# A change to a kernel

A Trainium2 kernel in Tile. Each change is traced through the code before it is run; then its result is given, and at the end why.

## The reference

~~~python
import jax, jax.numpy as jnp
from jax import lax
import numpy as np
D_MODEL = 1024
BATCH = 1
SEQ = 2048
DEPTH = 1
HEAD_DIM = 64
ATTN_WIDTH = 3 * D_MODEL // 4
N_ATTN_HEADS = ATTN_WIDTH // HEAD_DIM
CONV_WIDTH = D_MODEL - ATTN_WIDTH
MIX_WIDTH = ATTN_WIDTH + CONV_WIDTH
IN_WIDTH = 4 * ATTN_WIDTH + 4 * CONV_WIDTH
CONV_K = 3
DILATED_PATTERNS = ((128, 1), (512, 4), (2048, 16))
BLOCK = 128
ROPE_THETA = 10000.0
NORM_EPS = 1e-6
kernel_name = "hybrid_dilated_attn_shortconv_layer"
def rmsnorm(x, g):
    xf = x.astype(jnp.float32)
    y = xf * lax.rsqrt(jnp.mean(xf * xf, axis=-1, keepdims=True) + NORM_EPS)
    return (y * g.astype(jnp.float32)).astype(x.dtype)
def rope(t, pos):
    half = t.shape[-1] // 2
    inv_freq = ROPE_THETA ** (-jnp.arange(half, dtype=jnp.float32) * 2.0 / t.shape[-1])
    ang = pos.astype(jnp.float32)[:, None] * inv_freq[None, :]
    cos = jnp.cos(ang)[None, :, None, :]
    sin = jnp.sin(ang)[None, :, None, :]
    tf = t.astype(jnp.float32)
    t1, t2 = tf[..., :half], tf[..., half:]
    out = jnp.concatenate([t1 * cos - t2 * sin, t2 * cos + t1 * sin], axis=-1)
    return out.astype(t.dtype)
def banded_window_attn(q, k, v, window_keys):
    N, L, H, hd = q.shape
    Lp = -(-L // BLOCK) * BLOCK
    padw = ((0, 0), (0, Lp - L), (0, 0), (0, 0))
    q, k, v = jnp.pad(q, padw), jnp.pad(k, padw), jnp.pad(v, padw)
    nb = Lp // BLOCK
    qb = q.reshape(N, nb, BLOCK, H, hd)
    kb = k.reshape(N, nb, BLOCK, H, hd)
    vb = v.reshape(N, nb, BLOCK, H, hd)
    shift = ((0, 0), (1, 0), (0, 0), (0, 0), (0, 0))
    kk = jnp.concatenate([jnp.pad(kb, shift)[:, :-1], kb], axis=2)
    vv = jnp.concatenate([jnp.pad(vb, shift)[:, :-1], vb], axis=2)
    s = jnp.einsum('nbqhd,nbkhd->nbhqk', qb, kk).astype(jnp.float32) * (hd ** -0.5)
    qi = jnp.arange(BLOCK)[:, None]
    kj = jnp.arange(2 * BLOCK)[None, :]
    dist = qi + BLOCK - kj
    key_abs = jnp.arange(nb)[:, None, None] * BLOCK + kj[None] - BLOCK
    valid = (dist >= 0)[None] & (dist <= window_keys)[None] & (key_abs >= 0)
    s = jnp.where(valid[None, :, None], s, -jnp.inf)
    m = jnp.max(s, axis=-1, keepdims=True)
    p = jnp.exp(s - m)
    den = jnp.sum(p, axis=-1, keepdims=True)
    lse = (m + jnp.log(den))[..., 0]
    o = jnp.einsum('nbhqk,nbkhd->nbqhd', (p / den).astype(v.dtype), vv)
    o = o.reshape(N, Lp, H, hd)[:, :L]
    lse = lse.transpose(0, 1, 3, 2).reshape(N, Lp, H)[:, :L]
    return o, lse
def dilated_window_attn(q, k, v, window, dilation):
    B, S, H, hd = q.shape
    L = S // dilation
    def to_res(t):
        return t.reshape(B, L, dilation, H, hd).transpose(0, 2, 1, 3, 4).reshape(B * dilation, L, H, hd)
    o, lse = banded_window_attn(to_res(q), to_res(k), to_res(v), window // dilation)
    o = o.reshape(B, dilation, L, H, hd).transpose(0, 2, 1, 3, 4).reshape(B, S, H, hd)
    lse = lse.reshape(B, dilation, L, H).transpose(0, 2, 1, 3).reshape(B, S, H)
    return o, lse
def causal_depthwise_conv(u, w):
    S = u.shape[1]
    up = jnp.pad(u, ((0, 0), (CONV_K - 1, 0), (0, 0)))
    y = up[:, 0:S] * w[0]
    for j in range(1, CONV_K):
        y = y + up[:, j:j + S] * w[j]
    return y
def setup_inputs(seed: int = 0) -> dict:
    key = jax.random.key(seed)
    ks = jax.random.split(key, 6)
    x = jax.random.normal(ks[0], (BATCH, SEQ, D_MODEL), jnp.float32)
    norm_pre_g = 1.0 + 0.01 * jax.random.normal(ks[1], (D_MODEL,), jnp.float32)
    w_in = jax.random.normal(ks[2], (D_MODEL, IN_WIDTH), jnp.float32) * D_MODEL ** -0.5
    conv_w = jax.random.normal(ks[3], (CONV_K, CONV_WIDTH), jnp.float32) * CONV_K ** -0.5
    w_out = jax.random.normal(ks[4], (MIX_WIDTH, D_MODEL), jnp.float32) * MIX_WIDTH ** -0.5
    norm_post_g = 1.0 + 0.01 * jax.random.normal(ks[5], (D_MODEL,), jnp.float32)
    return {"x": x, "norm_pre_g": norm_pre_g, "w_in": w_in, "conv_w": conv_w,
            "w_out": w_out, "norm_post_g": norm_post_g}
def reference(x, norm_pre_g, w_in, conv_w, w_out, norm_post_g):
    B, S, _ = x.shape
    pos = jnp.arange(S)
    for _layer in range(DEPTH):
        h = rmsnorm(x, norm_pre_g)
        z = jnp.einsum('bsd,de->bse', h, w_in)
        A, C = ATTN_WIDTH, CONV_WIDTH
        cuts = np.cumsum([A, A, A, A, C, C, C])
        q, k, v, g_attn, c_h, c_b, c_c, g_conv = jnp.split(z, cuts, axis=-1)
        q = rope(q.reshape(B, S, N_ATTN_HEADS, HEAD_DIM), pos)
        k = rope(k.reshape(B, S, N_ATTN_HEADS, HEAD_DIM), pos)
        v = v.reshape(B, S, N_ATTN_HEADS, HEAD_DIM)
        outs, lses = [], []
        for window, dilation in DILATED_PATTERNS:
            o_i, lse_i = dilated_window_attn(q, k, v, window, dilation)
            outs.append(o_i)
            lses.append(lse_i)
        mix_w = jax.nn.softmax(jnp.stack(lses, axis=0), axis=0)
        o = jnp.sum(mix_w[..., None] * jnp.stack(outs, axis=0).astype(jnp.float32), axis=0)
        attn_out = o.astype(x.dtype).reshape(B, S, ATTN_WIDTH) * jax.nn.silu(g_attn)
        conv_out = c_b * causal_depthwise_conv(c_c * c_h, conv_w.astype(x.dtype))
        conv_out = conv_out * jax.nn.silu(g_conv)
        mixed = jnp.concatenate([attn_out, conv_out], axis=-1)
        y = jnp.einsum('bse,ed->bsd', mixed, w_out)
        x = x + rmsnorm(y, norm_post_g)
    return x
_drawn_inputs = setup_inputs
def setup_inputs(seed=0):
    import zlib
    import numpy as np
    out = dict(_drawn_inputs(seed))
    spreads = {}
    factors = {'norm_pre_g': 3.561, 'norm_post_g': 7.66}
    for name, (base, spread) in spreads.items():
        noise = np.random.default_rng([zlib.crc32(name.encode()), seed]).standard_normal(out[name].shape)
        drawn = base * np.exp(spread * noise) if base else spread * noise
        out[name] = __import__('jax').numpy.asarray(drawn.astype(out[name].dtype))
    for name, factor in factors.items():
        out[name] = (out[name] * factor).astype(out[name].dtype)
    return out
~~~

## The kernel

This version passes the check below. Parts that the changes do not touch are left out, as marked.

~~~python
import heapq
from contextlib import ExitStack
import numpy as np
import concourse.bass as bass
import concourse.tile as tile
from concourse import mybir
from concourse._compat import with_exitstack
F32 = mybir.dt.float32
F32R = mybir.dt.float32r
I32 = mybir.dt.int32
AF = mybir.ActivationFunctionType
ALU = mybir.AluOpType
PSUM = bass.MemoryType.PSUM
DRAM = bass.MemoryType.DRAM
S, D, C = 2048, 1024, 512
KT = D // 128
NB = S // C
HD = 64
NEG = -1.0e30
EPS = 1e-6
def _constants():
# ... lines 22 to 26 left out
    rope = np.empty((NB, 128, 2, C), np.float32)
    cs = np.concatenate([cos, cos, cos, cos], 0).reshape(128, NB, C)
# ... lines 29 to 45 left out
    ident = np.eye(128, dtype=np.float32)
    return rope, np.ascontiguousarray(
        np.concatenate([ident, prev1, cur1, far, far, prev4, diag4], 1).astype(np.float32))
class Slot:
    __slots__ = ("ap", "free")
    def __init__(self, ap=None):
        self.ap, self.free = ap, 0.0
class Ring(list):
    def __init__(self, slots, ordered=True, eng="ACT"):
        super().__init__(slots)
        self.ordered, self.eng, self.made, self.given = ordered, eng, 0, 0
    def __add__(self, other):
        return Ring(list(self) + list(other), self.ordered)
class Tok:
    __slots__ = ("ring", "slot", "left", "end", "hist", "n")
    def __init__(self, ring):
        self.ring, self.slot, self.left, self.end, self.hist = ring, None, 0, 0.0, {}
        self.n = ring.made
        ring.made += 1
    @property
    def ap(self):
        return self.slot.ap
class Op:
    __slots__ = ("eng", "dur", "prio", "fn", "deps", "toks", "start", "end", "land", "wait", "outs", "ready", "n", "mode")
class Plan:
# ... lines 71 to 103 left out
    def add(self, eng, dur, prio, fn, r=(), w=(), after=(), land=6.0, mode=0):
        op = Op()
        op.eng, op.dur, op.prio, op.fn, op.toks = eng, dur, prio, fn, []
        op.start = op.end = None
        op.land = land if eng == "DMA" and dur else 0.0
        op.n, op.mode = len(self.ops), mode
        deps = set(after)
        for k in r:
            self._access(op, k, False, deps)
        for k in w:
            self._access(op, k, True, deps)
        deps.discard(op)
        op.deps = deps
        op.outs = []
        op.wait = len(deps)
        op.ready = 0.0
        for d in deps:
            d.outs.append(op)
        self.ops.append(op)
        return op
    def schedule(self):
# ... lines 125 to 134 left out
        while done < len(self.ops):
# ... lines 136 to 143 left out
            while again:
                again = False
                for e in engines:
# ... lines 147 to 149 left out
                    for kept in ((True, False) if mode[e] else (False,)):
                        skipped = []
                        while cand[e]:
# ... lines 153 to 157 left out
                            skipped.append(item)
# ... lines 159 to 173 left out
                    for k in o.toks:
                        k.left -= 1
                        k.end = max(k.end, o.end + self.lag(e, k.ring.eng))
# ... lines 177 to 179 left out
                    for q in o.outs:
                        q.ready = max(q.ready, o.end + self.lag(e, q.eng))
                        q.wait -= 1
                        if not q.wait:
                            heapq.heappush(cand[q.eng], (q.prio, q.n, q))
                            heapq.heappush(events, q.ready)
        return t
    def _take(self, op, t):
        got = []
        for k in op.toks:
            if k.slot is None:
                s = self._slot(k, t)
                if s is None:
                    for k, free in got:
                        k.slot.free, k.slot = free, None
                        k.ring.given -= 1
                    return False
                got.append((k, s.free))
                s.free, k.slot = float("inf"), s
                k.ring.given += 1
        return True
    @staticmethod
    def _slot(tok, t):
        best = None
        if tok.ring.ordered and tok.n != tok.ring.given:
            return None
        for s in tok.ring:
            if s.free <= t and (best is None or s.free < best.free):
                best = s
        return best
    def emit(self):
        for o in sorted(self.ops, key=lambda o: (o.start, o.n)):
            o.fn()
def mmt(n):
    return max(0.109, n / 2400.0 + 0.013)
def actt(n, psum=False, ptr=False):
    return n / 1200.0 + (0.05 if psum else 0.093) + (0.093 if ptr else 0.0)
HALF = 0.12
def dvet(n):
    return n / 960.0 + 0.067
def poolt(n):
    return n * 0.00239 + 0.25
# ... lines 222 to 228 stand in the diff
    vec, act, pool = nc.vector, nc.scalar, nc.gpsimd
    ctx.enter_context(tc.manual_schedule())
    pl = Plan()
    add = pl.add
    def f(ap):
        return ap.bitcast(F32)
    cp = ctx.enter_context(tc.tile_pool(name="const", bufs=1))
    dram = ctx.enter_context(tc.tile_pool(name="dram", bufs=1, space=DRAM))
    psum = ctx.enter_context(tc.tile_pool(name="psum", bufs=1, space=PSUM))
    def ring(pool_, name, n, shape, dt=F32, eng="ACT"):
        return Ring([Slot(pool_.tile(shape, dt, name=f"{name}{i}")) for i in range(n)], name != "st",
                    "PE" if pool_ is psum else eng)
    cst = cp.tile([128, 7 * 128], F32, name="cst")
# ... lines 242 to 249 stand in the diff
    e_d = [dram.tile([4, 32, 4, 4], F32, name=f"ed{i}") for i in range(2)]
    a_d = [dram.tile([32, 4, 128], F32, name=f"ad{i}") for i in range(2)]
    z_r = ring(psum, "z", 3, [128, C])
    st_r = ring(psum, "st", 5, [128, C])
    zc_r = Ring(list(z_r) + list(st_r)[:1], False, "PE")
    xp_r = ring(cp, "xt", 9, [128, 2, C], F32R, "STREAM")
# ... lines 256 to 265 stand in the diff
    ap_ = attn.enter_context(tc.tile_pool(name="attn", bufs=1))
    KK = [ap_.tile([128, 4, NB * 128], F32R, name=f"kk{i}") for i in range(2)]
    q_r = ring(ap_, "q", 1, [128, 2, C], F32R)
    q1_r = ring(ap_, "q1", 1, [128, 2, C], F32R)
    v2_r = ring(ap_, "v2", 5, [128, 4, 4, 64], F32R)
    v1_r = ring(ap_, "v1", 3, [128, 4, 256], F32R)
# ... lines 272 to 290 stand in the diff
        vec.tensor_scalar(t.bitcast(I32), a.bitcast(I32), 1, None, op0=ALU.logical_shift_right)
        vec.tensor_scalar(y.bitcast(I32), t.bitcast(I32), -1.0, float(0x5F3759DF), op0=ALU.mult, op1=ALU.add)
        for _ in range(3):
            vec.tensor_tensor(t, y, y, op=ALU.mult)
            vec.scalar_tensor_tensor(t, t, -0.5, a, op0=ALU.mult, op1=ALU.mult)
            vec.scalar_tensor_tensor(y, t, 1.5, y, op0=ALU.add, op1=ALU.mult)
    def rsqrt_root(s):
        a, y, t = s[:, 1:2], s[:, 2:3], s[:, 3:4]
        vec.reciprocal(y, t)
        vec.scalar_tensor_tensor(t, y, y, a, op0=ALU.mult, op1=ALU.mult)
        vec.tensor_scalar(t, t, -0.5, 1.5, op0=ALU.mult, op1=ALU.add)
        vec.tensor_tensor(y, y, t, op=ALU.mult)
        return y
    URG = -1.0e5
    W = {}
    def weights_in(grp, i):
        pr = (4 * grp - 1) * 100 + 50 + 6 * i if grp else -150 + 5 * i
        raw, w = Tok(raw_r), Tok(wp_r)
        if grp in (0, 7):
            W[grp, i] = w
            add("DMA", dmat(256), pr, lambda: nc.sync.dma_start(raw.ap, w_in[i, :, grp, :]), w=[raw])
        else:
            j, k = divmod(i, 4)
            W[grp, j, k] = w
            add("DMA", dmat(256), pr, lambda: nc.sync.dma_start(
                raw.ap.rearrange("p (k c) -> p k c", k=2),
                w_in[2 * k:2 * k + 2, :, grp, j * 256:(j + 1) * 256].rearrange("k p c -> p k c")), w=[raw])
# ... lines 318 to 376 stand in the diff
        u, up, last = Tok(u_r), U.get(i), Tok(last_r)
        U[i] = last
        if b == 0:
# ... lines 380 to 403 stand in the diff
        pe, pr = URG + n * 100, n * 100 + 60
        u = p * NB + b
        w = 128 * (b + 1)
        sl = slice(b * 128, (b + 1) * 128)
# ... lines 408 to 415 stand in the diff
            add("ACT", actt(C, True), pe + j, lambda s=s, z=zs[j], j=j: act.activation(
                s.ap, z.ap, AF.Copy, scale=-0.125 if j else 1.0), r=[zs[j]], w=[s])
            for a in (0, 32, 64, 96):
                add("DMA", 0.5, pe + j, lambda s=s, r=r, a=a: nc.sync.dma_start(r.ap[a:a + 32], s.ap[a ^ 32:(a ^ 32) + 32]),
# ... lines 420 to 427 stand in the diff
            for (o, a, t, i, al), e in zip(steps, engines):
                eng, dur = (vec, dvet(C)) if e == "DVE" else (pool, poolt(C))
                add(e, dur, pr, lambda o=o, a=a, i=i, eng=eng: eng.tensor_tensor(o.ap, a.ap, cs.ap[:, i], op=ALU.mult),
                    r=[cs], w=[o])
            e = engines[2]
            eng, dur = (vec, dvet(C)) if e == "DVE" else (pool, poolt(C))
            add(e, dur, pr, lambda: eng.tensor_tensor(s.ap, s.ap, r.ap, op=ALU.add), r=[r], w=[s])
            return s
        k = rotate("k", ("DVE", "DVE", "DVE"))
        key = ("kk", b)
        add("ACT", actt(C) + HALF, pr, lambda: act.copy(KK[0][:, :, sl], by_r(k.ap)), r=[k], w=[key + (0,)])
        add("DVE", dvet(C) + HALF, pr, lambda: vec.tensor_tensor(
            KK[1][:, :, sl], by_r(k.ap), f(KK[0][:, :, sl]), op=ALU.subtract), r=[k, key + (0,)], w=[key + (1,)])
        q = rotate("q", ("POOL", "DVE", "POOL"))
        Q, Q1 = Tok(q_r), Tok(q1_r)
        add("ACT", actt(C) + HALF, pr, lambda: act.copy(Q.ap[:, 0], q.ap), r=[q], w=[(Q, 0)])
        add("DVE", dvet(C) + HALF, pr, lambda: vec.tensor_tensor(Q.ap[:, 1], q.ap, f(Q.ap[:, 0]), op=ALU.subtract),
            r=[q, (Q, 0)], w=[(Q, 1)])
        for l in range(2):
            add("POOL", poolt(C) / 2, pr, lambda l=l: pool.tensor_copy(
# ... lines 448 to 450 left out
        ps, v2, v1 = Tok(st_r), Tok(v2_r), Tok(v1_r)
        V2[u], V1[u] = v2, v1
        def vt():
            for r in range(4):
                nc.tensor.transpose(ps.ap[:, r * 128:(r + 1) * 128], vz.ap[:, r * 128:(r + 1) * 128], ident)
        add("PE", 0.44, pr, vt, r=[vz, "cst"], w=[ps, (v2, "hold")])
        def src():
            return ps.ap.rearrange("p (r h d) -> p r h d", r=4, h=2)
        add("ACT", actt(C, True), pr + URG, lambda: act.copy(v2.ap[:, :, 0:4:3, :], src()), r=[ps], w=[(v2, 0)])
        for h in range(2):
            add("DVE", dvet(256), pr + URG, lambda h=h: vec.tensor_tensor(
                v2.ap[:, :, 1 + h, :], src()[:, :, h, :], f(v2.ap[:, :, 3 * h, :]), op=ALU.subtract),
                r=[ps, (v2, 0)], w=[(v2, 1 + h)])
        d, dk = v_d[u % 2], ("vd", u % 2)
        for g in range(4):
            add("DMA", 0.5, pr, lambda g=g: nc.sync.dma_start(
                d[g].rearrange("(r j) c -> j r c", r=4), f(v2.ap[32 * g:32 * g + 32]).rearrange("j r k d -> j r (k d)")),
                r=[v2], w=[dk + (g,)], land=3.8)
        add("DMA", dmat(512), pr, lambda: nc.sync.dma_start(f(v1.ap), d.rearrange("g i c -> i g c")),
            r=[dk + (g,) for g in range(4)], w=[v1], land=5.0)
        E, sm = Tok(e_r), Tok(sm_r)
        def s4(i, h=None):
            a = sm.ap[:, 16 * i:16 * i + 8].rearrange("p (h r) -> p h r", h=2)
# ... lines 474 to 476 left out
        def score4(r0):
            ps = [Tok(st_r), Tok(st_r)]
            def qk():
                for r in range(r0, r0 + per):
                    for x, (i, j) in enumerate(products):
                        for h, (lo, hi) in enumerate(halves):
                            mm(ps[h].ap[:, (r - r0) * w:(r - r0 + 1) * w], Q.ap[lo:lo + 64, i, r * 128:(r + 1) * 128],
                               KK[j][lo:lo + 64, r, 0:w], start=x == 0, stop=x == 2)
            def rest():
                for h in range(2):
                    P4 = P[h, 4]
                    for r in range(r0, r0 + per):
                        add("DVE", dvet(w) + 0.01, pr + URG, lambda h=h, r=r, P4=P4: vec.tensor_tensor_reduce(
                            P4.ap[:, r, 0:w], ps[h].ap[:, (r - r0) * w:(r - r0 + 1) * w], mask4[:, C - w:], 1.0, 3.0e38,
                            op0=ALU.add, op1=ALU.min, accum_out=s4(0, h)[:, r:r + 1]), r=[ps[h], "masks"], w=[(P4, r), (sm, ("m", h, r))])
                    for r in range(r0, r0 + per):
                        add("ACT", actt(w) + 0.19, pr, lambda h=h, r=r, P4=P4: act.activation(
                            P4.ap[:, r, 0:w], P4.ap[:, r, 0:w], AF.Exp, bias=s4(0, h)[:, r:r + 1], scale=-1.0,
                            accum_out=s4(1, h)[:, r:r + 1]), r=[(sm, ("m", h, r))], w=[(P4, r), (sm, ("d", h, r))])
            return (3 * per * mmt(w), qk, [Q] + [("kk", j, i) for j in range(b + 1) for i in range(2)],
                    ps + [(P[h, 4], "hold") for h in range(2)], rest)
        def score1(g0):
            ps = [Tok(st_r), Tok(st_r)]
# ... lines 500 to 509 left out
            def rest():
                for h in range(2):
                    P1 = P[h, 1]
                    for j, g in enumerate(lo):
                        add("DVE", dvet(256) + 0.01, pr + URG, lambda h=h, j=j, g=g, P1=P1: vec.tensor_tensor_reduce(
                            P1.ap[:, g, lo[g]:], ps[h].ap[:, j * 256 + lo[g]:(j + 1) * 256], mask1[:, lo[g]:], 1.0, 3.0e38,
                            op0=ALU.add, op1=ALU.min, accum_out=E.ap[:, g, h:h + 1]), r=[ps[h], "masks"], w=[(P1, g), (E, ("m", h, g))])
                    for g in lo:
                        add("ACT", actt(256 - lo[g]) + 0.19, pr, lambda h=h, g=g, P1=P1: act.activation(
                            P1.ap[:, g, lo[g]:], P1.ap[:, g, lo[g]:], AF.Exp, bias=E.ap[:, g, h:h + 1], scale=-1.0,
                            accum_out=E.ap[:, g, 2 + h:3 + h]), r=[(E, ("m", h, g))], w=[(P1, g), (E, ("d", h, g))])
            return (6 * mmt(256), qk, [Q1] + [("kk", j, i) for j in (max(b - 1, 0), b) for i in range(2)],
                    ps + [(P[h, 1], "hold") for h in range(2)], rest)
        def probs(h, kind, blk, O):
            ps, pt = Tok(st_r), Tok(pt_r)
            m = len(blk)
            pp = P[h, kind]
            def tr():
                for i, (a, c) in enumerate(blk):
                    nc.tensor.transpose(ps.ap[:, i * 128:(i + 1) * 128], pp.ap[:, a, c * 128:(c + 1) * 128], ident)
# ... lines 530 to 533 left out
            add("DVE", dvet(m * 128), pr + URG, lambda: vec.tensor_tensor(
                pt.ap[:, :m, 1, :], p4(), f(pt.ap[:, :m, 0, :]), op=ALU.subtract), r=[ps, (pt, 0)], w=[(pt, 1)])
# ... lines 536 to 551 left out
        UU = {}
        def gather(h, kind, half, O):
            lo, hi = halves[h]
            a, t = UU[kind]
# ... lines 556 to 559 left out
            add("ACT", actt(256, True) + HALF / 2, pr + URG, lambda: act.copy(cols(a, lo), o()[hi:hi + 64, 0]), r=[O], w=[(a, (h, half))])
            add("ACT", actt(256, True) + HALF / 2, pr + URG, lambda: act.copy(cols(t, lo), o()[lo:lo + 64, 1]), r=[O], w=[(t, (h, half))])
            add("DVE", dvet(256), pr + URG, lambda: vec.tensor_tensor(cols(a, lo), o()[lo:lo + 64, 0], cols(a, lo), op=ALU.add),
                r=[O], w=[(a, (h, half))])
        for h in range(2):
            P[h, 4], P[h, 1] = Tok(p4_r), Tok(p1_r)
        groups = [score4(r) for r in range(0, 4, per)] + [score1(g) for g in (0, 2)]
        for i in range(0, len(groups), 2):
            visit = groups[i:i + 2]
            add("PE", sum(g[0] for g in visit), pr, lambda visit=visit: [g[1]() for g in visit], r=[k for g in visit for k in g[2]],
                w=[k for g in visit for k in g[3]], after=x_last, mode=1)
            for g in visit:
                g[4]()
        for kind in (4, 1):
            for h in range(2):
# ... lines 575 to 578 left out
                if h == 0:
                    UU[kind] = Tok(uu_r), Tok(uu_r)
                O = [Tok(st_r), Tok(st_r)]
# ... lines 582 to 585 left out
                if h == 1:
                    a, t = UU[kind]
                    add("POOL", poolt(C), pr, lambda a=a, t=t: pool.tensor_tensor(a.ap, a.ap, t.ap, op=ALU.add), r=[t], w=[a])
        X = Tok(ex_r)
        ed, ek = e_d[u % 2], ("ed", u % 2)
        for r in range(4):
            add("DMA", 0.5, pr, lambda r=r: nc.sync.dma_start(
                ed[:, :, r].rearrange("g j c -> j g c"), E.ap[32 * r:32 * r + 32]), r=[E], w=[ek + (r,)], land=2.9)
        add("DMA", 0.5, pr, lambda: nc.sync.dma_start(
            X.ap.rearrange("p r c -> p (r c)"), ed.rearrange("g j r c -> (g j) (r c)")), r=[ek + (r,) for r in range(4)], w=[X], land=3.0)
        wk = Tok(sm_r)
        def view(o, n_=8):
            return wk.ap[:, o:o + 8].rearrange("p (h r) -> p h r", h=2)
        def w_a():
            m1 = X.ap[:, :, 0:2].rearrange("p r h -> p h r")
            vec.tensor_tensor(view(0), m1, s4(0), op=ALU.min)
            vec.tensor_tensor(view(8), view(0), m1, op=ALU.subtract)
            vec.tensor_tensor(view(16), view(0), s4(0), op=ALU.subtract)
        add("DVE", 1.2, pr, w_a, r=[X, sm], w=[wk])
        add("ACT", 0.24, pr, lambda: act.activation(wk.ap[:, 8:24], wk.ap[:, 8:24], AF.Exp), w=[wk])
        pa, ar, ab = Tok(pa_r), Tok(t1_r), Tok(ab_r)
        def w_b():
            d1 = X.ap[:, :, 2:4].rearrange("p r h -> p h r")
            vec.tensor_tensor(view(0), view(8), d1, op=ALU.mult)
            vec.tensor_tensor(view(24), view(16), s4(1), op=ALU.mult)
            vec.tensor_tensor(view(0), view(0), view(24), op=ALU.add)
            vec.reciprocal(view(0), view(0))
            for i in range(2):
                vec.scalar_tensor_tensor(pa.ap[:, :, i:4:2].rearrange("p r h -> p h r"), view(8 + 8 * i), 0.5, view(0),
                                         op0=ALU.mult, op1=ALU.mult)
            vec.transpose(ar.ap.rearrange("p a b -> p (a b)"), pa.ap.rearrange("p a b -> p (a b)"))
        add("DVE", 2.4, pr, w_b, r=[X, sm], w=[wk, pa, ar])
        ad, ak = a_d[u % 2], ("ad", u % 2)
        add("DMA", 0.5, pr, lambda: nc.sync.dma_start(
            ad.rearrange("c g f -> g c f"), ar.ap.rearrange("p a b -> p (a b)")), r=[ar], w=[ak], land=2.0)
        for h in range(2):
            add("DMA", 0.73, pr, lambda h=h: nc.sync.dma_start(
                ab.ap[64 * h:64 * h + 64].rearrange("p i g f -> p (i g f)"),
                ad[2 * h:2 * h + 2].rearrange("i g f -> (i g f)").unsqueeze(0).to_broadcast([64, 1024])),
                r=[ak], w=[(ab, h)], land=8.0)
        def rows(t):
            return t.ap.rearrange("p (r g j) -> p g r j", r=4, g=4)
        def tokens(t):
# ... lines 629 to 651 stand in the diff
        conv = grp in (0, 7)
        zs = [Tok(zc_r if conv else z_r) for _ in range(4)]
        if n >= NB:
            for kt in range(KT):
                x_stream(n, kt)
        for pair in ((range(4),) if conv else (range(2), range(2, 4))):
          for kt in range(KT):
            for j in pair:
              xt, w = XT[n, kt], W[grp, kt] if conv else W[grp, j // 2, kt // 2]
              def proj(j=j, kt=kt, xt=xt, w=w, z=zs[j], conv=conv):
                part = j if conv else kt % 2 * 2 + j % 2
                js = slice(part * 128, (part + 1) * 128)
                mm(z.ap, w.ap[:, 0, js], xt.ap[:, 0], start=kt == 0, stop=False)
                mm(z.ap, w.ap[:, 0, js], xt.ap[:, 1], start=False, stop=False)
                mm(z.ap, w.ap[:, 1, js], xt.ap[:, 0], start=False, stop=kt == KT - 1)
              add("PE", 3 * (mmt(C) + 0.003), n * 100 + 50 + (kt if conv else j // 2 * 4 + kt / 2), proj, r=[xt, w], w=[zs[j]])
        if grp in (0, 7):
            conv_unit(n, grp // 7, b, zs)
# ... lines 670 to 677 stand in the diff
        attn.close()
        op_ = ctx.enter_context(tc.tile_pool(name="outp", bufs=1))
# ... lines 680 to 687 stand in the diff
        for s, t in zip(mx_r, ring(op_, "mx", 2, [128, 2, C], F32R)):
            s.ap = t.ap
        for s, t in zip(ys_r, ring(op_, "ys", 4, [128, 8])):
            s.ap = t.ap
    xr_r, y_r, ys_r, mx_r = (Ring([Slot() for _ in range(k)]) for k in (2, 2, 4, 2))
    gate = add("DMA", 0.0, 3300, open_out, after=attn_last, w=["open"])
    add("DMA", dmat(512), 3301, lambda: nc.sync.dma_start(OUT["gpost"], g_post.to_broadcast([128, D])), w=["gpost"], after=[gate])
    for e in range(KT):
        for j in range(2):
            raw = Tok(or_r)
            dl = slice(j * C, (j + 1) * C)
            add("DMA", dmat(256), 3302 + e, lambda e=e, dl=dl, raw=raw: nc.sync.dma_start(raw.ap, w_out[e * 128:(e + 1) * 128, dl]),
                w=[raw], after=[gate])
            add("ACT", actt(C), 3302 + e, lambda e=e, dl=dl, raw=raw: act.copy(OUT["wo"][e][:, 0, dl], raw.ap), r=[raw], w=[("wo", e, j, 0)])
            add("DVE", dvet(C), 3302 + e, lambda e=e, dl=dl, raw=raw: vec.tensor_tensor(
                OUT["wo"][e][:, 1, dl], raw.ap, f(OUT["wo"][e][:, 0, dl]), op=ALU.subtract), r=[raw, ("wo", e, j, 0)], w=[("wo", e, j, 1)])
    ms_r = mx_r + wp_r
    for b in range(NB):
        MX = []
        for e in range(KT):
            pr = 3320 + 100 * b + e
            raw, m = Tok(or_r), Tok(ms_r)
            add("DMA", dmat(256), pr, lambda e=e, b=b, raw=raw: nc.sync.dma_start(raw.ap, mix_d[e][b]), r=[("mix", e, b)], w=[raw], after=[gate])
            add("ACT", actt(C), pr, lambda raw=raw, m=m: act.copy(m.ap[:, 0], raw.ap), r=[raw], w=[(m, 0)])
            add("DVE", dvet(C), pr, lambda raw=raw, m=m: vec.tensor_tensor(m.ap[:, 1], raw.ap, f(m.ap[:, 0]), op=ALU.subtract),
                r=[raw, (m, 0)], w=[(m, 1)])
            MX.append(m)
        for i in range(4):
            pr = 3400 + 100 * b + 20 * i
            t0 = slice(b * C + i, (b + 1) * C, 4)
            xr, y, sq = Tok(xr_r), Tok(y_r), Tok(ys_r)
            add("DMA", dmat(512), pr - 30, lambda t0=t0, xr=xr: nc.sync.dma_start(xr.ap, x[t0]), w=[xr], after=[gate])
            ys = [Tok(st_r) for _ in range(2)]
            for j in range(2):
                for e in range(KT):
                    def proj(e=e, j=j, m=MX[e], z=ys[j], i=i):
                        il, dl = slice(i * 128, (i + 1) * 128), slice(j * C, (j + 1) * C)
                        wo = OUT["wo"][e]
                        mm(z.ap, m.ap[:, 0, il], wo[:, 0, dl], start=e == 0, stop=False)
                        mm(z.ap, m.ap[:, 0, il], wo[:, 1, dl], start=False, stop=False)
                        mm(z.ap, m.ap[:, 1, il], wo[:, 0, dl], start=False, stop=e == KT - 1)
                    add("PE", 3 * mmt(C), pr + e + 8 * j, proj, r=[MX[e], ("wo", e, j, 0), ("wo", e, j, 1)], w=[ys[j]])
            for j in range(2):
                dl = slice(j * C, (j + 1) * C)
                add("ACT", actt(C, True) + 0.1, pr + URG, lambda dl=dl, j=j, z=ys[j], y=y, sq=sq: act.activation(
                    y.ap[:, dl], z.ap, AF.Square, accum_out=sq.ap[:, 4 + j:5 + j]), r=[ys[j]], w=[(sq, 4 + j), (y, j)])
                if j == 0:
                    add("DVE", 0.07, pr + URG, lambda sq=sq: vec.tensor_scalar(
                        sq.ap[:, 0:1], sq.ap[:, 4:5], 1.0 / D, EPS, op0=ALU.mult, op1=ALU.add), r=[(sq, 4)], w=[(sq, 0)])
                add("DVE", dvet(C), pr + URG + 1, lambda dl=dl, z=ys[j], y=y: vec.tensor_tensor(
                    y.ap[:, dl], z.ap, OUT["gpost"][:, dl], op=ALU.mult), r=[ys[j], "gpost"], w=[(y, j)])
            add("ACT", 0.2, pr + URG, lambda sq=sq: act.activation(
                sq.ap[:, 3:4], sq.ap[:, 5:6], AF.Sqrt, bias=sq.ap[:, 0:1], scale=1.0 / D), r=[(sq, 0), (sq, 5)], w=[(sq, 3)])
            add("DVE", 0.07, pr + URG, lambda sq=sq: vec.tensor_scalar(
                sq.ap[:, 1:2], sq.ap[:, 5:6], 1.0 / D, sq.ap[:, 0:1], op0=ALU.mult, op1=ALU.add), r=[(sq, 0), (sq, 5)], w=[(sq, 1)])
            add("DVE", 4 * 0.19, pr + URG, lambda sq=sq: rsqrt_root(sq.ap), w=[sq])
            for j in range(2):
                dl = slice(j * C, (j + 1) * C)
                add("DVE", dvet(C) + 0.07, pr + URG + 2, lambda dl=dl, y=y, xr=xr, sq=sq: vec.scalar_tensor_tensor(
                    y.ap[:, dl], y.ap[:, dl], sq.ap[:, 2:3], xr.ap[:, dl], op0=ALU.mult, op1=ALU.add), r=[xr, sq], w=[(y, j)])
                add("DMA", dmat(256), pr, lambda t0=t0, y=y, dl=dl: nc.sync.dma_start(out[t0, dl], y.ap[:, dl]), r=[(y, j)])
    hybrid_layer.planned = pl.schedule()
    hybrid_layer.plan = pl
    pl.emit()
def _layout(x, norm_pre_g, w_in, conv_w, w_out, norm_post_g):
    x, w_in, w_out = (np.asarray(a) for a in (x, w_in, w_out))
    w3 = w_in.reshape(KT, 128, 4096)
    a, c = 768, 256
    def cols(start):
        return w3[:, :, start:start + 128]
    groups = []
    for i in range(2):
        groups.append([4 * a + i * 128, 4 * a + 2 * c + i * 128, 4 * a + c + i * 128, 4 * a + 3 * c + i * 128])
    order = [groups[0]] + [[a + p * 128, p * 128, 2 * a + p * 128, 3 * a + p * 128] for p in range(6)] + [groups[1]]
    w = np.stack([np.concatenate([cols(s) for s in g], 2) for g in order], 2)
# ... lines 763 to 768 stand in the diff
        "g_pre": np.ascontiguousarray(np.asarray(norm_pre_g).reshape(KT, 128).T),
        "g_post": np.ascontiguousarray(np.asarray(norm_post_g).reshape(1, D)),
        "rope": rope,
        "consts": consts,
    }
def kernel(x, norm_pre_g, w_in, conv_w, w_out, norm_post_g):
    import concourse.bacc as bacc
    from concourse.bass_utils import run_bass_kernel_spmd
    nc = bacc.Bacc("TRN2", target_bir_lowering=False, num_devices=1)
    arrays = _layout(x, norm_pre_g, w_in, conv_w, w_out, norm_post_g)
    aps = {n: nc.dram_tensor(f"in_{n}", a.shape, mybir.dt.from_np(a.dtype), kind="ExternalInput").ap()
           for n, a in arrays.items()}
    out = nc.dram_tensor("out_0", (S, D), F32, kind="ExternalOutput").ap()
    with tile.TileContext(nc) as tc:
        hybrid_layer(tc, out=out, **aps)
    r = run_bass_kernel_spmd(nc, [{f"in_{n}": a for n, a in arrays.items()}], core_ids=[0])
    return r.results[0]["out_0"].reshape(1, S, D)
~~~

## The check

Each version is built for the chip and then run in the instruction-level simulator with its race detector on. The run must end, and the outputs must be finite and agree with the reference within bounds. A version can fail by a data race, a semaphore race, a deadlock, NaN or inf, wrong values, a read of memory that it has not written, or a refusal by the build. The simulator fills memory that was never written with NaN and refuses most reads of bytes that still belong to an earlier tile. Tile gives a tile its slot at its first write; tiles of one tag take their slots in the order in which the code first writes them, while other ready work may be reordered; a deadlock over slots is found when the kernel is built. The race detector takes semaphore waits and drains, with what follows from them, as order. Queue order serves between TensorE's matmuls and transposes, except in the row-tile case below; on another engine it does not order a compute instruction's write after an earlier compute instruction's read, whatever the distance. It also counts as data races, when nothing orders them, two engines on one PSUM bank and 32-partition quadrant, reads included; two matmuls from different row tiles of one tiling mode into one bank and quadrant; and two Pool instructions in which different Q7 cores both read or both write the same 16 partitions, the cores being counted from each operand's start partition. A wait on an engine's compute instruction covers its earlier compute instructions. Most reads of SBUF or PSUM bytes last written under another tensor's name are refused, padding included.

## Change 1, to the kernel above

~~~diff
--- before.py
+++ after.py
@@ -222,7 +222,7 @@
 def dmat(kb):
     return max(0.5, kb / 352.0)
 @with_exitstack
-def hybrid_layer(ctx: ExitStack, tc: tile.TileContext, x, w_in, w_out, conv_w, g_pre, g_post,
+def hybrid_layer(ctx: ExitStack, tc: tile.TileContext, x, x_t, w_in, w_out, conv_w, g_pre, g_post,
                  rope, consts, out):
     nc = tc.nc
     mm = nc.tensor.matmul
@@ -242,8 +242,8 @@
     ident, mask1, mask4 = cst[:, 0:128], cst[:, 128:384], cst[:, 384:896]
     gp = cp.tile([128, KT], F32, name="gp")
     cw = cp.tile([128, 2, 3], F32, name="cw")
-    eps = cp.tile([128, 1], F32, name="eps")
-    eps2 = cp.tile([128, 1], F32, name="eps2")
+    ones = cp.tile([128, 128], F32R, name="ones")
+    t_d = [dram.tile([128, 3, C], F32, name=f"t{b}") for b in range(NB)]
     xt_d = [[dram.tile([128, 2, C], F32, name=f"xt{b}_{k}") for k in range(KT)] for b in range(NB)]
     mix_d = [[dram.tile([128, C], F32, name=f"mix{e}_{b}") for b in range(NB)] for e in range(KT)]
     v_d = [dram.tile([4, 128, 256], F32, name=f"vd{i}") for i in range(2)]
@@ -256,10 +256,9 @@
     wp_r = ring(cp, "w", 8, [128, 2, C], F32R)
     raw_r = ring(cp, "raw", 3, [128, C], F32, "STREAM")
     rp_r = ring(cp, "rp", 4, [128, C])
-    g_r = ring(cp, "g", 2, [128, C])
+    g_r = ring(cp, "g", 3, [128, C])
     uu = cp.tile([128, 4, C], F32, name="uu")
     uu_r = Ring([Slot(uu[:, i]) for i in range(4)])
-    m_r = ring(cp, "m", 2, [128, C])
     u_r = ring(cp, "u", 1, [128, 6, 128])
     last_r = ring(cp, "last", 2, [128, 2, 1])
     attn = ExitStack()
@@ -272,19 +271,18 @@
     p4_r = ring(ap_, "p4", 2, [128, 4, C])
     p1_r = ring(ap_, "p1", 2, [128, 4, 256])
     pt_r = ring(ap_, "pt", 3, [128, 4, 2, 128], F32R)
-    cs_r = ring(ap_, "cs", 1, [128, 2, C], F32, "STREAM")
+    cs_r = ring(cp, "cs", 1, [128, 3, C], F32, "STREAM")
     e_r = ring(ap_, "e", 2, [128, 4, 4])
     ex_r = ring(ap_, "ex", 2, [128, 4, 4])
     t1_r = ring(ap_, "t1", 2, [128, 4, 32])
     ab_r = ring(ap_, "ab", 1, [128, 2, 4, 128])
     pa_r = ring(ap_, "pa", 1, [128, 4, 32])
-    sm_r = ring(ap_, "sm", 4, [128, 64])
+    sm_r = ring(ap_, "sm", 3, [128, 64])
     for s in e_r + pa_r:
         vec.memset(s.ap, 0.0)
-    xs_r = Ring([Slot(p4_r[i].ap.rearrange("p a b -> p (a b)")[:, j * D:(j + 1) * D]) for i in range(2) for j in range(2)]
-                + [Slot(p1_r[i].ap.rearrange("p a b -> p (a b)")) for i in range(2)]
-                + [Slot(uu[:, i:i + 2].rearrange("p a b -> p (a b)")) for i in (0, 2)])
-    junk = cs_r[0].ap.rearrange("p a b -> p (a b)")
+    xs_r = Ring([Slot(p4_r[i].ap.rearrange("p a b -> p (a b)")[:, j * C:(j + 1) * C]) for i in range(2) for j in range(4)]
+                + [Slot(p1_r[i].ap.rearrange("p a b -> p (a b)")[:, j * C:(j + 1) * C]) for i in range(2) for j in range(2)]
+                + [Slot(uu[:, i]) for i in range(4)])
     def rsqrt_mean(s):
         ss, a, y, t = (s[:, 4 * k:4 * k + 4] for k in range(4))
         vec.tensor_scalar(a, ss, 1.0 / D, EPS, op0=ALU.mult, op1=ALU.add)
@@ -318,59 +316,70 @@
         add("ACT", actt(C), pr, lambda: act.copy(w.ap[:, 0], raw.ap), r=[raw], w=[(w, 0)])
         add("DVE", dvet(C) + 0.07, pr, lambda: vec.tensor_tensor(w.ap[:, 1], raw.ap, f(w.ap[:, 0]), op=ALU.subtract),
             r=[raw, (w, 0)], w=[(w, 1)], after=XL[i - 1:i] if grp == 0 and i else ())
-    XT, XL = {}, []
+    XT, XL, x_last = {}, [], []
     def x_chunk(b):
-        pr = b * 100 - 60 if b else -200
-        xn = []
-        root = Tok(sm_r) if b else None
-        for i in range(4):
-            t = Tok(xs_r)
-            rows = slice(b * C + i, (b + 1) * C, 4)
-            add("DMA", dmat(512), b * 100 - 160 + i, lambda t=t, rows=rows: nc.sync.dma_start(t.ap, x[rows]), w=[t])
-            s, k = (root, i) if b else (Tok(sm_r), 0)
-            add("ACT", actt(D), pr + i, lambda t=t, s=s, k=k: act.activation(junk, t.ap, AF.Square, accum_out=s.ap[:, k:k + 1]),
-                r=[t], w=[(s, k), "junk"])
-            if b == 0:
-                add("ACT", 0.2, pr + i, lambda s=s: act.activation(s.ap[:, 3:4], s.ap[:, 0:1], AF.Sqrt, bias=eps, scale=1.0 / D),
-                    r=["eps", (s, 0)], w=[(s, 3)])
-                add("DVE", 0.07, pr + i, lambda s=s: vec.tensor_scalar(
-                    s.ap[:, 1:2], s.ap[:, 0:1], 1.0 / D, EPS, op0=ALU.mult, op1=ALU.add), r=[(s, 0)], w=[(s, 1)])
-                def norm(t=t, s=s):
-                    vec.tensor_scalar(t.ap, t.ap, rsqrt_root(s.ap), None, op0=ALU.mult)
-                add("DVE", 1.5, pr + i, norm, r=[s], w=[t])
-            xn.append(t)
-        if b:
-            after = XL[4:5] if b == 1 else ()
-            add("DVE", 2.6, pr + 4, lambda: rsqrt_mean(root.ap), w=[root], after=after)
-            for i, t in enumerate(xn):
-                add("DVE", 0.75, pr + 4 + i, lambda i=i, t=t: vec.tensor_scalar(
-                    t.ap, t.ap, root.ap[:, 8 + i:9 + i], None, op0=ALU.mult), r=[root], w=[t])
+        raws = []
         for kt in range(KT):
-            ps, s = Tok(st_r), Tok(xp_r)
+            raw, s = Tok(xs_r), Tok(xp_r)
             XT[b, kt] = s
-            def tr(kt=kt, ps=ps):
-                for i in range(4):
-                    nc.tensor.transpose(ps.ap[:, i * 128:(i + 1) * 128], xn[i].ap[:, kt * 128:(kt + 1) * 128], ident)
             pos = 8 * b + kt - 4
-            p2 = pos // 8 * 100 + 49.5 + pos % 8 if pos >= 0 else -100 + kt
-            xpre = add("PE", 0.44, p2, tr, r=xn + ["cst"], w=[ps, (s, "hold")])
-            x_last.append(xpre)
-            add("ACT", actt(C, True, True), p2 + URG, lambda kt=kt, ps=ps, s=s: act.activation(
-                s.ap[:, 0], ps.ap, AF.Copy, scale=gp[:, kt:kt + 1]), r=[ps, "gp"], w=[(s, 0)])
-            XL.append(add("DVE", dvet(C), p2 + URG, lambda kt=kt, ps=ps, s=s: vec.scalar_tensor_tensor(
-                s.ap[:, 1], ps.ap, gp[:, kt:kt + 1], f(s.ap[:, 0]), op0=ALU.mult, op1=ALU.subtract),
-                r=[ps, "gp", (s, 0)], w=[(s, 1)]))
-            add("DMA", dmat(512), p2 + 60, lambda kt=kt, s=s: nc.sync.dma_start(xt_d[b][kt], f(s.ap)), r=[s], w=[("xt", b, kt)])
-    x_last = []
+            p2 = -151 + 5 * kt if b == 0 else pos // 8 * 100 + 49.5 + pos % 8
+            add("DMA", dmat(256), p2 if b == 0 else b * 100 - 100 + kt, lambda kt=kt, raw=raw: nc.sync.dma_start(raw.ap, x_t[b, kt]), w=[raw])
+            x_last.append(add("ACT", actt(C), p2 if b == 0 else p2 + URG, lambda kt=kt, raw=raw, s=s: act.activation(
+                s.ap[:, 0], raw.ap, AF.Copy, scale=gp[:, kt:kt + 1]), r=[raw, "gp"], w=[(s, 0)]))
+            XL.append(add("DVE", dvet(C), p2 if b == 0 else p2 + URG, lambda kt=kt, raw=raw, s=s: vec.scalar_tensor_tensor(
+                s.ap[:, 1], raw.ap, gp[:, kt:kt + 1], f(s.ap[:, 0]), op0=ALU.mult, op1=ALU.subtract),
+                r=[raw, "gp", (s, 0)], w=[(s, 1)]))
+            x_last.append(XL[-1])
+            add("DMA", dmat(512), max(p2, -50) + 60, lambda kt=kt, s=s: nc.sync.dma_start(xt_d[b][kt], f(s.ap)), r=[s], w=[("xt", b, kt)])
+            raws.append(raw)
+        pr = b * 100 - 40
+        for kt, raw in enumerate(raws):
+            x_last.append(add("ACT", actt(C), pr + kt, lambda raw=raw: act.activation(raw.ap, raw.ap, AF.Square), w=[raw]))
+            if kt:
+                x_last.append(add("POOL", poolt(C), pr + kt, lambda raw=raw, a=raws[0]: pool.tensor_tensor(a.ap, a.ap, raw.ap, op=ALU.add),
+                                  r=[raw], w=[raws[0]]))
+        acc, sq, ps, tp = raws[0], Tok(q_r), Tok(st_r), Tok(st_r)
+        root, t = Tok(sm_r), Tok(cs_r)
+        T[b] = t
+        pr += 8
+        add("ACT", actt(C), pr, lambda: act.copy(sq.ap[:, 0], acc.ap), r=[acc], w=[(sq, 0)])
+        x_last.append(add("DVE", dvet(C), pr, lambda: vec.tensor_tensor(sq.ap[:, 1], acc.ap, f(sq.ap[:, 0]), op=ALU.subtract),
+                          r=[acc, (sq, 0)], w=[(sq, 1)]))
+        def total():
+            for i in range(2):
+                mm(ps.ap, ones, sq.ap[:, i], start=i == 0, stop=i == 1)
+        add("PE", 2 * mmt(C), pr, total, r=[sq, "ones"], w=[ps])
+        def scale():
+            for i in range(4):
+                vec.tensor_tensor_reduce(raws[1].ap[:, 0:128], ps.ap[:, i * 128:(i + 1) * 128], ident, 1.0, 0.0,
+                                         op0=ALU.mult, op1=ALU.add, accum_out=root.ap[:, i:i + 1])
+            rsqrt_mean(root.ap)
+        x_last.append(add("DVE", 3.6, pr, scale, r=[ps, "cst"], w=[root, raws[1]]))
+        def spread():
+            for i in range(4):
+                nc.tensor.transpose(tp.ap[:, i * 128:(i + 1) * 128], root.ap[:, 8 + i:9 + i].to_broadcast([128, 128]), ident)
+        add("PE", 0.44, pr, spread, r=[root, "cst"], w=[tp, (t, "hold")])
+        add("ACT", actt(C, True), pr + URG, lambda: act.copy(t.ap[:, 2], tp.ap), r=[tp], w=[(t, 2)])
+        add("DMA", dmat(512), b * 100 - 50, lambda: nc.sync.dma_start(t.ap[:, 0:2], rope[b]), w=[(t, 0)])
+        for i in range(2):
+            add("DVE", dvet(C), pr + 10, lambda i=i: vec.tensor_tensor(t.ap[:, i], t.ap[:, i], t.ap[:, 2], op=ALU.mult), r=[(t, 2)], w=[(t, 0)])
+        add("DMA", dmat(768), pr + 60, lambda: nc.sync.dma_start(t_d[b], t.ap), r=[t], w=[("t", b)])
+    T = {}
     def x_stream(n, kt):
         s = XT[n, kt] = Tok(xp_r)
         add("DMA", dmat(512), n * 100 - 20 + kt, lambda: nc.sync.dma_start(f(s.ap), xt_d[n % NB][kt]), r=[("xt", n % NB, kt)], w=[s])
-    def silu2(z, pr):
-        g = Tok(g_r)
-        add("ACT", actt(C, True), pr, lambda: act.activation(g.ap, z.ap, AF.Tanh, scale=0.5), r=[z], w=[g])
-        add("DVE", dvet(C) + 0.07, pr, lambda: vec.scalar_tensor_tensor(g.ap, g.ap, 1.0, z.ap, op0=ALU.add, op1=ALU.mult),
-            r=[z], w=[g])
+    def silu2(z, t, pr):
+        g, th = Tok(g_r), Tok(rp_r)
+        add("DVE", dvet(C), pr, lambda: vec.tensor_tensor(g.ap, z.ap, t.ap[:, 2], op=ALU.mult), r=[z, t], w=[g])
+        add("ACT", actt(C), pr, lambda: act.activation(th.ap, g.ap, AF.Tanh, scale=0.5), r=[g], w=[th])
+        add("DVE", dvet(C) + 0.07, pr, lambda: vec.scalar_tensor_tensor(g.ap, th.ap, 1.0, g.ap, op0=ALU.add, op1=ALU.mult),
+            r=[th], w=[g])
         return g
+    def table(b, prio):
+        t = Tok(cs_r)
+        add("DMA", dmat(768), prio, lambda: nc.sync.dma_start(t.ap, t_d[b]), r=[("t", b)], w=[t])
+        return t
     U = {}
     def conv_unit(n, i, b, zs):
         pe, pr = URG + n * 100, n * 100 + 60
@@ -380,24 +389,28 @@
             add("DVE", 0.07, pe, lambda: vec.memset(u.ap[:, 0:2, 0:1], 0.0), w=[(u, 0)])
         else:
             add("DVE", 0.15, pe, lambda: vec.tensor_copy(u.ap[:, 0:2, 0:1], up.ap), r=[up], w=[(u, 0)])
-        hh, bb, y, m = Tok(rp_r), Tok(rp_r), Tok(rp_r), Tok(m_r)
-        add("ACT", actt(C, True), pe, lambda: act.copy(hh.ap, zs[0].ap), r=[zs[0]], w=[hh])
+        t = table(b, pr - 100) if i else T[b]
+        hh, bb = Tok(rp_r), Tok(rp_r)
+        add("DVE", dvet(C), pe, lambda: vec.tensor_tensor(hh.ap, zs[0].ap, t.ap[:, 2], op=ALU.mult), r=[zs[0], (t, 2)], w=[hh])
         add("DVE", dvet(C), pe, lambda: vec.tensor_tensor(
             u.ap[:, 2:].rearrange("p r i -> p (r i)"), zs[1].ap, hh.ap, op=ALU.mult), r=[zs[1], hh], w=[(u, 1)])
+        add("POOL", poolt(C), pe, lambda: pool.tensor_tensor(
+            u.ap[:, 2:].rearrange("p r i -> p (r i)"), u.ap[:, 2:].rearrange("p r i -> p (r i)"), t.ap[:, 2], op=ALU.mult), r=[t], w=[(u, 1)])
         add("DVE", 0.25, pe, lambda: vec.tensor_copy(u.ap[:, 0:2, 1:], u.ap[:, 4:6, 0:127]), r=[(u, 1)], w=[(u, 2)])
         add("DVE", 0.15, pe, lambda: vec.tensor_copy(last.ap, u.ap[:, 4:6, 127:128]), r=[(u, 1)], w=[last])
         def tap(j):
             return u.ap[:, j:j + 4].rearrange("p r i -> p (r i)")
-        add("ACT", actt(C, True), pe, lambda: act.copy(bb.ap, zs[2].ap), r=[zs[2]], w=[bb])
-        g = silu2(zs[3], pe)
+        add("DVE", dvet(C), pe, lambda: vec.tensor_tensor(bb.ap, zs[2].ap, t.ap[:, 2], op=ALU.mult), r=[zs[2], (t, 2)], w=[bb])
+        g = silu2(zs[3], t, pe)
+        y = Tok(rp_r)
         add("ACT", actt(C, ptr=True), pr, lambda: act.activation(y.ap, tap(0), AF.Copy, scale=cw[:, i, 0:1]), r=[u, "cw"], w=[y])
         for j in (1, 2):
             add("DVE", dvet(C) + 0.07, pr, lambda j=j: vec.scalar_tensor_tensor(
                 y.ap, tap(j), cw[:, i, j:j + 1], y.ap, op0=ALU.mult, op1=ALU.add), r=[u, "cw"], w=[y])
         add("POOL", poolt(C), pr, lambda: pool.tensor_tensor(y.ap, y.ap, bb.ap, op=ALU.mult), r=[bb], w=[y])
-        add("DVE", dvet(C) + 0.07, pr, lambda: vec.scalar_tensor_tensor(m.ap, y.ap, 0.5, g.ap, op0=ALU.mult, op1=ALU.mult),
-            r=[y, g], w=[m])
-        add("DMA", dmat(256), pr, lambda: nc.sync.dma_start(mix_d[6 + i][b], m.ap), r=[m], w=[("mix", 6 + i, b)])
+        add("DVE", dvet(C) + 0.07, pr, lambda: vec.scalar_tensor_tensor(g.ap, y.ap, 0.5, g.ap, op0=ALU.mult, op1=ALU.mult),
+            r=[y], w=[g])
+        add("DMA", dmat(256), pr, lambda: nc.sync.dma_start(mix_d[6 + i][b], g.ap), r=[g], w=[("mix", 6 + i, b)])
     V1, V2 = {}, {}
     first_attn = []
     def attn_unit(n, p, b, zs):
@@ -408,8 +421,7 @@
         def by_r(a):
             return a.rearrange("p (r i) -> p r i", r=4)
         halves = ((0, 64), (64, 0))
-        cs = Tok(cs_r)
-        add("DMA", dmat(512), pr - 100, lambda: nc.sync.dma_start(cs.ap, rope[b]), w=[cs], after=x_last)
+        cs = table(b, pr - 100)
         rot = {}
         for j, c in enumerate("kq"):
             s, r = Tok(rp_r), Tok(rp_r)
@@ -420,8 +432,8 @@
                     r=[s], w=[(r, a)], land=2.1)
             rot[c] = s, r
         vz = Tok(rp_r)
-        add("ACT", actt(C, True), pe + 2, lambda: act.copy(vz.ap, zs[2].ap), r=[zs[2]], w=[vz])
-        gs = silu2(zs[3], pe + 3)
+        add("DVE", dvet(C), pe + 2, lambda: vec.tensor_tensor(vz.ap, zs[2].ap, cs.ap[:, 2], op=ALU.mult), r=[zs[2], cs], w=[vz])
+        gs = silu2(zs[3], cs, pe + 3)
         def rotate(c, engines):
             s, r = rot[c]
             steps = ((s, s, cs, 0, ALU.mult), (r, r, cs, 1, ALU.mult))
@@ -629,23 +641,22 @@
             return t.ap.rearrange("p (g r j) -> p g r j", g=4, r=4)
         def weight(i):
             return ab.ap[:, i].rearrange("p g (r j) -> p g r j", r=4)
-        a4, a1, m = UU[4][0], UU[1][0], Tok(m_r)
+        a4, a1 = UU[4][0], UU[1][0]
         add("DVE", dvet(C), pr, lambda: vec.tensor_tensor(rows(a4), rows(a4), weight(1), op=ALU.mult), r=[ab], w=[a4])
         add("DVE", dvet(C), pr, lambda: vec.tensor_tensor(tokens(a1), tokens(a1), weight(0), op=ALU.mult), r=[ab], w=[a1])
         add("POOL", poolt(C) + 0.2, pr, lambda: pool.tensor_tensor(rows(a4), rows(a4), tokens(a1), op=ALU.add), r=[a1], w=[a4])
-        add("POOL", poolt(C), pr, lambda: pool.tensor_tensor(m.ap, a4.ap, gs.ap, op=ALU.mult), r=[a4, gs], w=[m])
-        attn_last.append(add("DMA", dmat(256), pr, lambda: nc.sync.dma_start(mix_d[p][b], m.ap), r=[m], w=[("mix", p, b)]))
+        add("POOL", poolt(C), pr, lambda: pool.tensor_tensor(gs.ap, a4.ap, gs.ap, op=ALU.mult), r=[a4], w=[gs])
+        attn_last.append(add("DMA", dmat(256), pr, lambda: nc.sync.dma_start(mix_d[p][b], gs.ap), r=[gs], w=[("mix", p, b)]))
     attn_last = []
-    add("DVE", 0.07, -1e6, lambda: vec.memset(eps, EPS), w=["eps"])
-    add("ACT", 0.2, -1e6, lambda: act.activation(eps2, eps, AF.Sqrt), r=["eps"])
-    add("DMA", 0.5, -156.5, lambda: nc.sync.dma_start(ident, consts[:, 0:128]), w=["cst"])
-    add("DMA", 1.2, 0, lambda: nc.sync.dma_start(cst[:, 128:], consts[:, 128:]), w=["masks"])
+    add("DMA", 0.5, -110, lambda: nc.sync.dma_start(ident, consts[:, 0:128]), w=["cst"])
+    add("DVE", 0.2, -1e6, lambda: vec.tensor_scalar(ones, ident, 0.0, 1.0, op0=ALU.mult, op1=ALU.add), r=["cst"], w=["ones"])
     add("DMA", 0.5, -156.4, lambda: nc.sync.dma_start(gp, g_pre), w=["gp"])
+    add("DMA", 1.2, 200, lambda: nc.sync.dma_start(cst[:, 128:], consts[:, 128:]), w=["masks"])
     add("DMA", 0.5, -100, lambda: nc.sync.dma_start(cw, conv_w), w=["cw"])
-    for b in range(NB):
-        x_chunk(b)
     for n in range(8 * NB):
         grp, b = divmod(n, NB)
+        if n < NB:
+            x_chunk(b)
         if b == 0:
             for kt in range(KT):
                 weights_in(grp, kt)
@@ -670,8 +681,7 @@
         else:
             attn_unit(n, grp - 1, b, zs)
     OUT = {}
-    ro_r = Ring([Slot() for _ in range(5)])
-    or_r = uu_r + raw_r + ro_r
+    or_r = uu_r + raw_r + Ring([Slot(cs_r[0].ap[:, i]) for i in range(3)]) + rp_r + g_r
     def open_out():
         if OUT:
             return
@@ -680,8 +690,6 @@
         OUT["wo"] = [op_.tile([128, 2, D], F32R, name=f"wo{e}") for e in range(KT)]
         OUT["gpost"] = op_.tile([128, D], F32, name="gpost")
         for s, t in zip(xr_r, ring(op_, "xr", 2, [128, D])):
-            s.ap = t.ap
-        for s, t in zip(ro_r, ring(op_, "ro", 5, [128, C])):
             s.ap = t.ap
         for s, t in zip(y_r, ring(op_, "y", 2, [128, D])):
             s.ap = t.ap
@@ -763,6 +771,7 @@
     rope, consts = _constants()
     return {
         "x": np.ascontiguousarray(x.reshape(S, D)),
+        "x_t": np.ascontiguousarray(x.reshape(NB, 128, 4, KT, 128).transpose(0, 3, 4, 2, 1)).reshape(NB, KT, 128, C),
         "w_in": np.ascontiguousarray(w),
         "w_out": np.ascontiguousarray(w_out),
         "conv_w": np.ascontiguousarray(np.asarray(conv_w).reshape(3, 2, 128).transpose(2, 1, 0)),
~~~

### Trace

1. The diff, in order.
 - Signature: new input `x_t`.
 - `eps`, `eps2` go; `ones` [128,128] F32R and DRAM `t_d` come.
 - `g` ring 2 to 3, `m` ring gone.
 - `cs` moves from the `attn` pool to `const`, [128,3,C], one slot; `sm` 4 to 3; `xs_r` becomes 16 slots of C over `p4`, `p1`, `uu`; `junk` goes.
 - `x_chunk` loads pre-transposed x, sums squares and builds a per-token scale in `t.ap[:, 2]`, which also multiplies the rope table; the result goes to `t_d`.
 - `silu2`, `conv_unit`, `attn_unit` apply that scale; `table` reloads it.
 - `m` is replaced by in-place `g`/`gs`.
 - Constant loads are reordered; `x_chunk` is called inside the n loop.
 - `or_r` becomes `uu_r + raw_r`, three aliases of `cs_r[0]`, `rp_r` and `g_r`; `ro` goes.
 - `_layout` adds `x_t`.

2. Layout of `x_t`. Token b*512 + i*4 + r sits at [b, i, r] of the reshape; transposed to [b, kt, d, r, i], column r*128+i. The old code took rows `b*C+i` step 4 as block i, so the column order is the same. Shape (4,8,128,512) fits `x_t[b, kt]` into a [128,512] slot. Consistent.

3. Scale arithmetic. The eight raws are squared in place after both `s.ap` halves have read them (raw is the write key). Pool sums into `raws[0]`. `sq` hi and lo go through `ones`, so every partition of `ps` holds the column total. `tensor_tensor_reduce` with `ident` picks column i*128+p on partition p into `root[:, i]`. `rsqrt_mean` puts y in columns 8..11, and `spread` reads `root.ap[:, 8 + i:9 + i]`, broadcast and transposed: out[p, c] = y[c]. Block i again matches. Two matmuls, start on the first, stop on the second, one bank. Right.

4. Is every projection scaled once? q and k: both rope products use tables already multiplied by the scale, so s and its swapped copy r carry it. v: `vz` times `cs.ap[:, 2]`. Gate: `g` is scaled before tanh. Conv: `hh` once, then `u` again by Pool, so c_c*c_h has two factors; `bb` one. All needed factors appear. The 0.5 of the conv gate stays.

5. New operands. Pool touches only `raws`, `u`, `t`, `gs`, all SBUF. `vec` with `z.ap` has one PSUM input each. `ones` is written from `ident` after "cst". `ident` times zero is finite. Legal.

6. Aliases of `xs_r`: slots over `p4`, `p1` and `uu` have their own `free`. What keeps attention off them? The score PE op has `after=x_last`, and all four chunks are added at n = 0..3, before the first attention unit at n = 4. `x_last` holds the scaled copies, squares, Pool adds, the `sq` subtraction and `scale` (which writes `raws[1]`). P writes and `uu` writes follow the score op. This list covers every last use, so the alias closes.

7. Ring `cs`, one slot, ordered. Tokens: T[0]..T[3], then tables n = 4..31. T[b] frees after its store to `t_d` and conv unit b. The conv z banks need XT and W, and the evacuations need `t`. No loop. Ring `rp`: conv takes hh, bb, th, y = 4 of 4; attention takes six, where `r_k` and `s_k` free after rotation without needing vz or th. It progresses. `q_r` is taken first by chunks, then by units, in that order.

8. Space. `const` gains `cs` 6 KiB, a `g` of 2 KiB and `ones` 0.5 KiB, and drops 4 KiB of `m`; the attention pool drops 4 KiB of `cs`; the output pool drops 10 KiB of `ro`. Growth is not a concern.

9. Now `or_r`: `Ring([Slot(cs_r[0].ap[:, i]) for i in range(3)])`. `uu_r`, `raw_r`, `rp_r`, `g_r` pass through `__add__`, which keeps the same Slot objects, so their `free` is shared. The three cs entries are new Slot objects, with `free` = 0.0, over bytes that `cs_r[0]` also owns. Does anything hold them back while a table lives in `cs`? The load has `w=[raw], after=[gate]`, and `gate` has `after=attn_last`. `attn_last` gets only `mix_d[p][b]` stores of attention units, n = 4..27.

10. Who uses `cs` after attention? `t = table(b, pr - 100) if i else T[b]`, with i = grp // 7 = 1 for n = 28..31: four tables are loaded and read by hh, u, bb and silu2 of the last conv units. None of those operations is in `attn_last`, and their keys are the `cs_r` tokens, not the `or_r` ones.

11. Can the gate open before n = 31 has read its table? Projections of a conv unit: 4*8 steps of 3*(0.226+0.003), about 22 us; four units about 88 us on PE after unit 27's projections, and each waits for its four z banks. Unit 27's tail: rotation, scores, transposes, DMA bounces of 2.9, 3.0, 2.0 and 8.0 us, then weighting; several tens of us, with PE priority 2760 ahead of conv's 2850 and up. Rings `uu` (two units) and `q` (one) keep the backlog short. So the gate opens, by this estimate, during the conv units.

12. Which slot is then taken? `_slot` chooses the smallest `free`; 0.0 beats every used slot, so the first three w_out loads go to `cs[:, 0]`, `cs[:, 1]`, `cs[:, 2]` at once. The table loads have priority n*100-40 and are issued whenever the single slot frees, so a table for 29, 30 or 31 is normally resident, waiting for its z.

13. Does Tile repair that? `emit` writes the operations in planned start order. Tile's dependencies then preserve that order: table DMA, w_out DMA into `cs[:, 2]`, then `zs[0].ap * t.ap[:, 2]`. There is no race, and the bytes are initialised under the same tile. The conv unit multiplies by w_out numbers of size about 1/32 with either sign, not the rms scale. Alternatively a table lands over a w_out piece before its copy to `wo`. Either corrupts finite values, and every later token block with that `wo` piece, or the block of that conv unit, is off.

14. Remaining: `rp_r` and `g_r` in `or_r` share Slots with the conv tokens, so those are tracked. The in-place `gs`, stored to `mix_d`, is read-ordered by its token. The lines of `_access` are left out; the printed keys give it no link between the aliases.

15. Forecast: the certain structure is an untracked alias of `cs` with only attention's end as guard. It does damage when the gate precedes the last conv reads, which the durations favour. No earlier refusal, race or deadlock was found, so finite wrong values are expected.

Verdict before the run: it gives wrong values (chance of passing: 27 in 100).

### Result

The version gave wrong values.

~~~text
output 0 (1, 2048, 1024): relative error 9.941e-01 (under 2e-2 is asked for); farthest at (0, 1944, 156): -37.17796325683594 for 15.407119750976562
~~~

## Trying a fix

Steps 9 to 13 found it: untracked `cs` aliases in `or_r` open on `attn_last` alone, fitting 9.941e-01 and -37.17796325683594 for 15.407119750976562. The gate must also follow the last conv units' table reads; ending it with their stores keeps the reuse.

~~~diff
--- before.py
+++ after.py
@@ -411,5 +411,7 @@
         add("DVE", dvet(C) + 0.07, pr, lambda: vec.scalar_tensor_tensor(g.ap, y.ap, 0.5, g.ap, op0=ALU.mult, op1=ALU.mult),
             r=[y], w=[g])
-        add("DMA", dmat(256), pr, lambda: nc.sync.dma_start(mix_d[6 + i][b], g.ap), r=[g], w=[("mix", 6 + i, b)])
+        store = add("DMA", dmat(256), pr, lambda: nc.sync.dma_start(mix_d[6 + i][b], g.ap), r=[g], w=[("mix", 6 + i, b)])
+        if i:
+            attn_last.append(store)
     V1, V2 = {}, {}
     first_attn = []
~~~

Each store follows every read of its table through `hh`, `u`, `bb` and `g`, so no `w_out` load can meet a live table, and none is later overwritten by one. No space is added. Output loads also no longer take `rp` or `g` slots that the conv units await. The remaining risk is a second wrong value elsewhere, or a left-out use of `attn_last`; the rest of the scale arithmetic traces correctly. Chance of passing: 85 in 100.

The patched version passed the check.

The run confirms that holding the gate for the four group-7 stores removes the wrong values; the patched version was not run on a chip. It does not show which slot overlap occurred. The patch cures the fault but adds more order than needed: `gpost` and the loads into `uu_r` and `raw_r`, which share nothing with the tables, wait too. That overlap with the last conv units is given up, while the reuse of `cs` stays.

## Why change 1 failed

The rule comes from the kernel's code: `_slot` judges a slot only by its own `free`, so two Slot objects over the same bytes exclude each other only through `after` edges or shared keys. Before the change, `ro_r` had tiles of its own and no table was read by the conv units. A chip would be harmed too, since the wrong order is in the program; not run.

The trace in hindsight. The verdict and the forecast were right. Steps 9 and 10 decided it: new Slots over `cs_r[0]`, guarded only by attention's end, while four more tables come.

Step 11's "Rings `uu` (two units)" holds only in part. Each unit takes `Tok(uu_r), Tok(uu_r)` for kinds 4 and 1, four tokens on four slots, so two whole units do not fit. Each `t` has its last use in the Pool add into `a`, so a next unit can begin while the one before keeps `a4` and `a1`. The other numbers recount: 32 steps of about 0.69 us make 22 us, 88 for four.

When the gate opens was an estimate; `schedule` is printed only in part and `_access` not at all. The failing run and the pass of the patched version, whose only change is the later gate, bear out that output loads came too early, but do not tell step 13's two orders apart.

To carry over. When a planner tracks slots by their own `free` field, check each new Slot built over an existing slot's bytes: list every later user of the old ring, and see whether dependencies, by `after` edges or shared keys, put each of them wholly before the new slot's use or wholly after it.
